# A change to a kernel

A Trainium2 kernel in raw Bass. Each change is traced through the code before it is run; then its result is given, and at the end why.

## The inputs

From the reference program:

~~~python
D_MODEL = 1024
BATCH = 1
SEQ = 256
DEPTH = 2
N_A_LAYERS = DEPTH // 2
N_B_LAYERS = DEPTH - N_A_LAYERS
CONV_WIDTH = 31
DIFF_HEADS = 8
DIFF_HEAD_DIM = 64
DIFF_V_DIM = 2 * DIFF_HEAD_DIM
ROT_DIM = DIFF_HEAD_DIM // 4
ROPE_THETA = 500000.0
Q_BLOCK = 128
MEM_TOKENS = 256
MEM_HEADS = 4
MEM_HEAD_DIM = D_MODEL // MEM_HEADS
FFN_HIDDEN = -(-(8 * D_MODEL) // (3 * 256)) * 256
RMS_EPS = 1e-6
LN_EPS = 1e-5
SUBLN_EPS = 1e-5
DEPTH_2 = 1
HEAD_DIM = 64
N_HEADS = D_MODEL // HEAD_DIM
NSA_HEADS = N_HEADS // 2
SWA_HEADS = N_HEADS - NSA_HEADS
NSA_KV = 2
NSA_GROUP = NSA_HEADS // NSA_KV
SWA_KV = 2
SWA_GROUP = SWA_HEADS // SWA_KV
MIX_WIDTH = (NSA_HEADS + SWA_HEADS) * HEAD_DIM
SWA_WINDOW = 128
NSA_WINDOW = 512
CMP_LEN = 32
CMP_STRIDE = 16
CMP_HIDDEN = 256
SLC_BLOCK = 64
SLC_TOPK = 16
NSA_BRANCHES = 3
BAND_QBLOCK = 128
SLC_QCHUNK = 64
D_FF = 2816
CONV_WIDTH_2 = 3
ROPE_THETA_2 = 10000.0
NEG = -1e30
BIG = 1e9
IN_WIDTH = int(sum(IN_SIZES))
def setup_inputs(seed=0):
    out = dict(first_inputs(seed))
    for name, value in second_inputs(seed + 1).items():
        if name != "x":
            out[name + "_2"] = value
    return out
def setup_inputs(seed=0):
    import zlib
    import numpy as np
    out = dict(_drawn_inputs(seed))
    spreads = {}
    factors = {'norm_mix': 3.047,
     'norm_mem': 8.0,
     'conv_b_pw1': 4.466,
     'conv_ln_b': 3.877,
     'kv_norm': 3.374,
     'diff_lambda_q1': 3.781,
     'diff_lambda_k1': 5.542,
     'diff_lambda_q2': 2.847,
     'diff_lambda_k2': 5.1,
     'diff_subln_g': 3.686,
     'swa_sinks_2': 4.062,
     'conv_b_2': 3.345}
    for name, (base, spread) in spreads.items():
        noise = np.random.default_rng([zlib.crc32(name.encode()), seed]).standard_normal(out[name].shape)
        drawn = base * np.exp(spread * noise) if base else spread * noise
        out[name] = __import__('jax').numpy.asarray(drawn.astype(out[name].dtype))
    for name, factor in factors.items():
        out[name] = (out[name] * factor).astype(out[name].dtype)
    return out
~~~

## The kernel

This version passes the check below. Parts that the changes do not touch are left out, as marked.

~~~python
import concourse.bass as bass
from concourse import mybir
from contextlib import ExitStack, contextmanager
import math
import numpy as np
F32 = mybir.dt.float32
F32R = mybir.dt.float32r
BF16 = mybir.dt.bfloat16
I32 = mybir.dt.int32
U32 = mybir.dt.uint32
ALU = mybir.AluOpType
ACT = mybir.ActivationFunctionType
AX_X = mybir.AxisListType.X
P = 128
D = 1024
S = 256
# ... lines 17 to 29 left out
CMP_LEN, CMP_STRIDE = 32, 16
NCMP = S // CMP_STRIDE - 1
# ... lines 32 to 41 left out
PLAN = [
    ("pw1", 8, 8), ("memk", 4, 4), ("memv", 8, 8), ("pw2", 4, 4),
    ("memq0", 4, 4), ("attn_mem0", 0, 4), ("memo0", 4, 4), ("gu0", 22, 22), ("down0", 12, 4),
    ("diffk", 4, 4), ("diffq", 4, 4), ("diffv", 4, 4), ("memk1", 4, 0), ("attn_diff", 0, 8), ("diffo", 4, 4),
    ("memq1", 4, 4), ("attn_mem1", 0, 4), ("memo1", 4, 4), ("gu1", 22, 22), ("down1", 12, 4),
    ("win", 8, 8), ("winv", 2, 2), ("cmp", 4, 2), ("attn_nsa", 0, 8), ("wout", 4, 4),
# ... lines 48 to 57 left out
NTILES = {n: t for n, t, _ in PLAN}
# ... lines 59 to 123 left out
def build(nc, weights, consts, x_in, mem_in, positions, out):
    ctx = ExitStack()
    with ctx:
        def sb(name, shape, dt=F32, where=ctx):
            return where.enter_context(nc.sbuf_tensor(name, shape, dt))
        def sem(name):
            return ctx.enter_context(nc.semaphore(name))
# ... lines 131 to 152 left out
        ones = sb("ones", [P, P])
# ... lines 154 to 185 left out
        acc = [ctx.enter_context(nc.psum_tensor(f"acc{j}", [P, 2, S], F32)) for j in range(2)]
        sc = ctx.enter_context(nc.psum_tensor("sc", [P, 4, 2 * S], F32))
        tp = ctx.enter_context(nc.psum_tensor("tp", [P, 2 * S], F32))
        st = ctx.enter_context(nc.psum_tensor("st", [P, 2 * S], F32))
        tap_sums = sc[:, 0, 0:S], sc[:, 1, 0:S]
        first_acc = tp[:, :].rearrange("p (a b) -> p a b", a=2)
        second_tp = acc[1][:, :, :].rearrange("p a b -> p (a b)")
# ... lines 193 to 198 left out
        tile_done, acc_free = sem("tile_done"), sem("acc_free")
# ... lines 200 to 204 left out
        t_done, pt_ready, pv_done = sem("t_done"), sem("pt_ready"), sem("pv_done")
# ... lines 206 to 218 left out
        sq = Steps(s_sq, [("mix0", 4), ("ln", 4), ("pw2", 4), ("memo0", 4), ("down0", 4), ("attn_diff", 8), ("diffo", 4),
                          ("memo1", 4), ("down1", 4), ("attn_nsa", 8), ("wout", 4), ("post", 4), ("down2", 4)])
# ... lines 221 to 297 left out
        ATTN = {"attn_mem0": mem_units(0), "attn_diff": diff_units(), "attn_mem1": mem_units(1),
                "attn_nsa": nsa_units()}
        CMP_UNIT = 8
        U0, n_units = {}, 0
        for name, _, _ in PLAN:
# ... lines 303 to 305 left out
        CMP_UNIT += U0["attn_nsa"]
# ... lines 307 to 314 left out
        def _(sp):
# ... lines 316 to 362 left out
        def _(pool):
# ... lines 364 to 374 left out
            with pc.loop(DC + 2, 4, 2) as i:
                for b in range(2):
                    pool.wait_ge(prod_ready, 2 * i + (b - 3))
                    n = CONV_ACT[b] // 2
                    while n > 1:
# ... lines 380 to 396 left out
        def _(pe):
# ... lines 398 to 404 left out
            def late_keys(k, part):
# ... lines 406 to 411 left out
                for c in range(4 * (part % 2), 4 * (part % 2) + 4):
                    mm = pe.matmul(acc[1][:, m, :], raw[k % 2][:, c, m * P:(m + 1) * P], MEM[:, c, :],
# ... lines 414 to 416 left out
            def whole(j, name, i, per, k, turned=False, src=None):
# ... lines 418 to 424 left out
                for m in range(2):
                    o = slice(m * P, (m + 1) * P)
                    for c in range(KC):
                        w, x = src[:, c, :], MEM[:, c, :]
                        mm = pe.matmul(acc[j][:, m, :], x[:, o] if turned else w[:, o], w if turned else x,
                                       start=c == 0, stop=c == KC - 1)
                mm.then_inc(tile_done, 1)
            def columns(j, xhi, xlo, m, ks=range(KC), turned=False, first=True, last=True, to=None):
                o = slice(m * P, (m + 1) * P)
                for k in ks:
                    w, wl, x, xl = whi[j][:, k, :], wlo[j][:, k, :], xhi[:, k, :], xlo[:, k, :]
                    a, z = first and k == ks[0], last and k == ks[-1]
                    dst = (acc[j] if to is None else to)[:, m, :]
# ... lines 438 to 490 left out
            def down(name, source):
                def group(i, g, follow=False):
                    pe.wait_ge(acc_free, 2 * i + (G0[name] + g + 1))
                    for part in range(3):
                        j = (3 * g + part) % 2
                        ks = range(8 * part, min(8 * part + 8, FC))
                        tile_in(6 * i + (L0[name] + 3 * g + part))
                        for some in (ks[:4], ks[4:]):
                            if follow:
                                pe.wait_ge(s_h, h.at(source, some[-1] // 2 + 1))
                            for m in range(2):
                                for k in some:
                                    o = slice(m * P, (m + 1) * P)
                                    mm = three(acc[g][:, m, :], whi[j][:, k - 8 * part, o], wlo[j][:, k - 8 * part, o],
                                               FH[:, k, :], FL[:, k, :], m == k == 0, m == 1 and k == FC - 1)
                        mm.then_inc(tile_done, 1)
                group(0, 0, follow=True)
                group(0, 1)
                for g in range(2):
                    group(1, g)
            def norm_stats(name, src=SQ, ready=None, chunks=DC):
                if N0[name] > 0:
                    pe.wait_ge(st_used, N0[name])
                for k in range(chunks):
                    if ready:
                        ready(k)
                    mm = pe.matmul(st[:, 0:S], ones[:, :], src[:, k, :], start=k == 0, stop=k == chunks - 1)
                mm.then_inc(stat_ready, 1)
            def norm(name, before):
                norm_stats(name, SQ, lambda k: pe.wait_ge(s_sq, sq.at(before, k // 2 + 1)) if k % 2 == 0 else None)
            def to_tokens(name):
                pe.wait_ge(st_used, N0[name] + 1)
                pe.wait_ge(acc_free, G0[{"attn1": "diffk", "pre2": "win"}[name]] + 3)
                for tt in range(NT):
                    mm = pe.matmul(st[:, tt:tt + 1], R[0:1, tt * P:(tt + 1) * P], ones[0:1, 0:1], start=True, stop=True)
                mm.then_inc(tokens_ready, 1)
            def group_stats(name, g):
                norm_name, columns_of = {"attn_diff": ("sub", lambda slot: slot), "attn_nsa": ("out2", lambda slot: slot // 4)}[name]
                slot = [u["slot"] for u in ATTN[name] if u["group"] == g][0] - (Q_SLOT if name == "attn_nsa" else 0)
                pe.wait_ge(s_sq, sq.at(name, g + 1))
                if g == 0:
                    pe.wait_ge(st_used, N0[norm_name])
                for tt in range(NT):
                    col = 2 * columns_of(slot) + tt
                    mm = pe.matmul(st[:, col:col + 1], SQ[:, slot, tt * P:(tt + 1) * P], ones[:, 0:1],
                                   start=g == tt == 0, stop=g == 7 and tt == NT - 1)
                if g == 7:
                    mm.then_inc(stat_ready, 1)
            def spread(name, jobs):
                pe.wait_ge(rt_ready, RT[name] + 1)
                for col, dst in jobs:
                    mm = pe.matmul(dst, rt[:, RT[name], col:col + 1].broadcast_to((P, P)), ident, start=True, stop=True)
                mm.then_inc(spread_ready, 1)
            def cmp_scores(n):
                banks = [sc[:, 2 * (n % 2) + m, 0:P].rearrange("p (c t k) -> p c t k", c=4, t=2) for m in range(2)]
                for c in range(4):
                    for qt in range(NT):
                        for m in range(2):
                            r = slice(64 * m, 64 * m + 64)
                            pe.matmul(banks[m][:, c, qt, 0:NCMP], A[r, Q_SLOT + c, qt * P:(qt + 1) * P], KCm[r, 0:NCMP],
                                      start=c == qt == 0, stop=False)
                for qt in range(NT):
                    for m in range(2):
                        mask = cmask_b[:, 16 * qt:16 * qt + NCMP].unsqueeze(1).broadcast_to((P, 4, NCMP))
                        mm = pe.matmul(banks[m][:, :, qt, 0:NCMP], ident_b[:, :], mask, start=False, stop=qt == NT - 1)
                return mm
            def nsa_scores(u, n):
                nk, qt, c = u["keys"], u["qt"], u["c"]
                dst = [two_branches(sc[:, 2 * (n % 2) + m, :], nk) for m in range(2)]
                for m in range(2):
                    r = slice(64 * m, 64 * m + 64)
                    pe.matmul(dst[m], A[r, Q_SLOT + c, qt * P:(qt + 1) * P], A[r, KS_SLOT:KS_SLOT + 2, 0:nk], start=True, stop=False)
                for m in range(2):
                    mm = pe.matmul(dst[m][:, :, nk - P:nk], ident_b[:, :], causal_b[:, :].unsqueeze(1).broadcast_to((P, 2, P)),
                                   start=False, stop=True)
                return mm
            def nsa_values(u):
                qt, c = u["qt"], u["c"]
                for b in range(2):
                    for kt in range(qt + 1):
                        for m in range(2):
                            r = slice(64 * m, 64 * m + 64)
                            pe.matmul(acc[0][r, 0, qt * P:(qt + 1) * P], V2[:, kt, b * P + 64 * m:][:, 0:64],
                                      PT[:, b, m * S + kt * P:][:, 0:P], start=b == kt == 0, stop=False)
                for m in range(2):
                    r = slice(64 * m, 64 * m + 64)
# ... lines 577 to 582 stand in the diff
                ends = {u["group"]: k for k, u in enumerate(units)}
                for s in range(len(units) + 3):
                    if s in steps:
                        steps[s]()
                    if s < len(units):
                        u, n = units[s], u0 + s
                        if n >= 2:
                            pe.wait_ge(exp_done, n - 1)
                        if u["kind"] == "cmp":
                            mm = cmp_scores(n)
                        elif u["kind"] == "nsa":
                            mm = nsa_scores(u, n)
                        for m, (products, masks) in enumerate(u.get("S", ())):
                            dst = sc[:, 2 * (n % 2) + m, :]
                            for k, (q, key) in enumerate(products):
                                mm = pe.matmul(dst[:, 0:u["keys"]], q, key, start=k == 0,
                                               stop=k == len(products) - 1 and not masks)
                        for m, (products, masks) in enumerate(u.get("S", ())):
                            dst = sc[:, 2 * (n % 2) + m, :]
                            for k, (mask, c0, w) in enumerate(masks):
                                mm = pe.matmul(dst[:, c0:c0 + w], ident_b[:, :], mask if w < P else mask[:, :],
                                               start=False, stop=k == len(masks) - 1)
# ... lines 605 to 610 stand in the diff
                        if u["kind"] == "cmp":
                            for qt in range(NT):
                                for m in range(2):
                                    mm = pe.transpose(tp[:, (2 * qt + m) * P:(2 * qt + m + 1) * P],
                                                      PC[:, qt, m, :, :].rearrange("p c k -> p (c k)"), ident)
                        elif u["kind"] == "nsa":
                            for b, bank in enumerate((tp[:, :], second_tp)):
                                for kt in range(u["qt"] + 1):
                                    for m in range(2):
                                        mm = pe.transpose(bank[:, m * S + kt * P:][:, 0:P],
                                                          EW[:, n % 2, m, b * u["keys"] + kt * P:][:, 0:P], ident)
                        for m, c0, w, to in u.get("T", ()):
                            mm = pe.transpose(tp[0:w, to:to + P], E[:, n % 3, m, c0:c0 + w], ident)
                        mm.then_inc(t_done, 1)
# ... lines 625 to 630 stand in the diff
                            mm = nsa_values(u)
                        for (rows, c0, w), v, (kn, p0, pw), first, last in u.get("PV", ()):
                            dst = acc[g % 2 if "mem" in name else 0][:, :, :].rearrange("p a b -> p (a b)")
                            mm = pe.matmul(dst[rows, c0:c0 + w], v, PT[0:kn, n % 2, p0:p0 + pw], start=first, stop=last)
# ... lines 635 to 641 stand in the diff
                    group_stats(name, summed)
                    summed += 1
            stage("pw1", Hhi, Hlo, source="x0", norm_name="mix0")
            pe.wait_ge(mem_loaded, 16)
            with loop(pe, 2) as i:
                for j in range(2):
                    whole(j, "memk", i, 2, j)
            def value_tile(k):
                whole(k % 2, "memv", 0, 8, k, turned=True, src=held[k % 2] if k >= 6 else None)
            def mean_of(chunks):
                for k in chunks:
                    pe.wait_ge(conv_done, 1 + k + 1)
                    mm = pe.matmul(st[:, 0:S], ones[:, :], UC[:, k, :], start=k == 0, stop=k == DC - 1)
                return mm
            for k in (0, 1, 2):
                value_tile(k)
            pe.wait_ge(st_used, N0["ln_mu"])
            mean_of(range(5))
            value_tile(3)
            mean_of((5, 6))
            value_tile(4)
            mean_of((7,)).then_inc(stat_ready, 1)
            value_tile(5)
            pe.wait_ge(squares_summed, SUMMED.index("ln_var") + 1)
            norm_stats("ln_var", chunks=2)
            for k in (6, 7):
                value_tile(k)
            stage("pw2", Ohi, Olo, source="ln")
            pe.wait_ge(consts_ready, 1)
            for layer, before in ((0, "pw2"), (1, "diffo")):
                stage(f"memq{layer}", Hhi, Hlo, source=before, norm_name=f"mem{layer}")
                pe.wait_ge(acc_free, G0[f"attn_mem{layer}"] + 2)
                attention(f"attn_mem{layer}")
                stage(f"memo{layer}", Ohi, Olo, source=f"attn_mem{layer}")
                stage(f"gu{layer}", Hhi, Hlo, source=f"memo{layer}", norm_name=f"ffn{layer}")
                down(f"down{layer}", f"gu{layer}")
                if layer == 1:
                    break
                stage("diffk", Hhi, Hlo, source="down0", norm_name="attn1")
                stage("diffq", H2hi, H2lo)
                to_tokens("attn1")
                stage("diffv", Hhi, Hlo, turned=True)
                pe.wait_ge(acc_free, G0["attn_diff"] + 2)
                pe.wait_ge(rot_used, ROT0["win"])
                attention("attn_diff", between={0: (0, 0), 1: (0, 1), 2: (0, 2), 3: (0, 3), 5: (1, 0), 7: (1, 1), 9: (1, 2), 11: (1, 3),
                                                13: (2, 0), 15: (2, 1), 17: (2, 2), 18: (2, 3)})
                for part in range(4):
                    late_keys(3, part)
                pe.wait_ge(late_free, 4)
                spread("sub", [(2 * hd + tt, sc[:, hd // 2, (hd % 2) * S + tt * P:][:, 0:P])
                               for hd in range(DIFF_HEADS) for tt in range(NT)])
                stage("diffo", Ohi, Olo, source="sub")
            stage("win", Hhi, Hlo, source="down1", norm_name="pre2")
            to_tokens("pre2")
            stage("winv", Hhi, Hlo, turned=True)
            for kv in range(2):
                pe.wait_ge(s_h, h.at("z", kv + 1))
                pe.wait_ge(acc_free, G0["cmp"] + kv + 1)
                for part in range(2):
                    tile_in(L0["cmp"] + 2 * kv + part)
                    for k in range(KC):
                        z = [FHf[:, (2 * kv + l) * 480 + (8 * part + k) * ROWS:][:, 0:ROWS] for l in range(2)]
                        mm = three(acc[kv][0:ROWS, 0, :], z[0], z[1], whi[part][:, k, :], wlo[part][:, k, :],
                                   part == k == 0, part == 1 and k == KC - 1)
                    mm.then_inc(tile_done, 1)
            def turn_hidden():
                pe.wait_ge(hid_ready, 2)
                pe.wait_ge(st_used, N0["pre2"] + 1)
                for kv in range(2):
                    for m in range(2):
                        mm = pe.transpose(st[:, (2 * kv + m) * 64:][:, 0:ROWS], SG[0:ROWS, kv, m * P:(m + 1) * P],
                                          C("ident")[0:ROWS, 0:ROWS])
                mm.then_inc(hid_turned, 1)
            def compressed():
                pe.wait_ge(hid_copied, 1)
                for hd in range(2):
                    for m in range(2):
                        pe.matmul(st[64 * hd:64 * hd + 64, S:S + NCMP], C("cmp_w2", 64 * m, 64),
                                  HCm[:, 0, m, hd, 0:NCMP], start=m == 0, stop=m == 1)
                for hd in range(2):
                    for m in range(2):
                        for c in range(4):
                            mm = pe.matmul(st[32 * c:32 * c + 32, S + P + 64 * hd:][:, 0:64], HCm[:, 1, m, hd, :],
# ... lines 725 to 727 left out
            pe.wait_ge(acc_free, G0["attn_nsa"] + 2)
            attention("attn_nsa", {3: turn_hidden, 5: compressed, 8: lambda: pe.wait_ge(cmp_ready, 1)})
# ... lines 730 to 736 left out
        def _(act):
# ... lines 738 to 794 left out
            def as_it_is(name, k):
                at = ROT_SLOT[name] + 2 * k
                act.wait_ge(tile_done, T0[name] + k + 1)
                src = first_acc if k == 0 and name != "diffq" else acc[k % 2][:, :, :]
# ... lines 799 to 808 left out
            def late_keys(k):
                act.wait_ge(tile_done, T0["memk1"] + k + 1)
                act.activation(pair(MKV, DC + 2 * k), acc[1][:, :, :], ACT.Copy).then_inc(late_free, 1)
# ... lines 812 to 842 left out
            def attention(name, steps={}):
                units, u0 = ATTN[name], U0[name]
                def copy_probabilities(u, n):
# ... lines 846 to 858 left out
                    if u["kind"] in ("mem", "diff") or u["keys"] == S:
                        w = max(to for *_, to in u["T"]) + P
# ... lines 861 to 864 left out
                for s in range(len(units) + 5):
# ... lines 866 to 894 left out
                    if s >= 5 and units[s - 5]["last"]:
# ... lines 896 to 899 left out
                        else:
                            slot = units[s - 5]["slot"]
                            to = slot - (Q_SLOT if name == "attn_nsa" else 0)
# ... lines 903 to 957 left out
            def key_tile(k):
                act.wait_ge(tile_done, T0["memk"] + k + 1)
                act.activation(pair(MKV, 2 * k), acc[k % 2][:, :, :], ACT.Copy).then_inc(acc_free, 1)
            def value_tile(k):
                act.wait_ge(tile_done, T0["memv"] + k + 1)
                act.activation(pair(MKV, 2 * DC + 2 * k), acc[k % 2][:, :, :], ACT.Copy).then_inc(acc_free, 1)
# ... lines 964 to 1001 left out
            for layer in range(2):
# ... lines 1003 to 1012 left out
                attention("attn_diff", {5: lambda: late_keys(0), 12: lambda: late_keys(1)})
# ... lines 1014 to 1041 left out
            attention("attn_nsa")
# ... lines 1043 to 1048 left out
        def _(dve):
# ... lines 1050 to 1082 left out
            def inverse_root(name, n, div, eps, dst, times=None, between=None):
                dve.wait_ge(stat_ready, N0[name] + 1)
                v, y, a = (nw[:, q, 0:n] for q in range(3))
                if times is None:
                    dve.tensor_scalar(v, st[:, 0:n], 1.0 / div, eps, op0=ALU.mult, op1=ALU.add).then_inc(st_used, 1)
                    dve.wait_ge(st_used, N0[name] + 1)
                else:
                    dve.scalar_tensor_tensor(out=v, in0=st[:, 0:n], scalar=1.0 / div, in1=times, op0=ALU.mult, op1=ALU.mult)\
# ... lines 1091 to 1116 left out
            def residual(name, per, outs, last_stage=False):
                for start, stop in ([(0, 2)] if not last_stage else [(0, 1), (1, 2)]):
                    with loop(dve, stop, start) as i:
                        for g in range(2):
# ... lines 1121 to 1127 left out
                            if name in ("wout", "down2"):
                                dve.tensor_copy(pair(M2, c), acc[g][:, :, :]).then_inc(acc_free, 1)
# ... lines 1130 to 1133 left out
                            elif name == "pw2":
                                dve.scalar_tensor_tensor(out=pair(X, c)[:, 0, :], in0=acc[g][:, 0, :], scalar=col("b_pw2", c),
                                                         in1=pair(X, c)[:, 0, :], op0=ALU.add, op1=ALU.add)
                                dve.scalar_tensor_tensor(out=pair(X, c)[:, 1, :], in0=acc[g][:, 1, :], scalar=col("b_pw2", c + 1),
                                                         in1=pair(X, c)[:, 1, :], op0=ALU.add, op1=ALU.add).then_inc(acc_free, 1)
                            else:
                                dve.tensor_tensor(out=pair(X, c), in0=acc[g][:, :, :], in1=pair(X, c), op=ALU.add)\
# ... lines 1141 to 1170 left out
            def times_r(dst, j, first=False):
                src = first_acc if first else acc[j][:, :, :]
# ... lines 1173 to 1272 left out
            def attention(name, steps={}):
                units, u0 = ATTN[name], U0[name]
                def copy_out(s):
                    if 4 <= s < len(units) + 4 and units[s - 4]["last"]:
                        n, g = u0 + s - 4, units[s - 4]["group"]
                        a = acc[(G0[name] + g) % 2 if "mem" in name else 0]
# ... lines 1279 to 1347 left out
            dve.memset(ones[:, :], 1.0)
# ... lines 1349 to 1391 left out
            def pw1_tile(t):
                tile("pw1", 0, 8, t)
                dst, src = (TU, acc[1]) if t % 2 else (TG, acc[0] if t else first_acc)
# ... lines 1395 to 1435 left out
            for p in range(4):
                u = pair(UC, 2 * p)
                ins = dve.scalar_tensor_tensor(out=u, in0=both(st[:, 0:S]), scalar=-1.0 / D, in1=u, op0=ALU.mult, op1=ALU.add)
# ... lines 1439 to 1469 left out
            def to_tokens(name):
                dve.wait_ge(tokens_ready, RT[name] - 1)
                link(dve.tensor_copy(rt[:, RT[name], 0:NT], st[:, 0:NT]))
            def values(name, dst, norm_name):
                to_tokens(norm_name)
                for start, stop in ((0, 1), (1, 2)):
                    with loop(dve, stop, start) as i:
                        for j in range(2):
                            tile(name, i, 2, j)
                            for tt in range(NT):
                                ins = dve.tensor_scalar(dst(i, j, tt), acc[j][:, tt, :], rt[:, RT[norm_name], tt:tt + 1], None, op0=ALU.mult)
# ... lines 1481 to 1484 left out
            for layer in range(2):
# ... lines 1486 to 1505 left out
                attention("attn_diff")
# ... lines 1507 to 1509 left out
                dve.wait_ge(acc_free, G0["attn_diff"] + 8 + 2)
# ... lines 1511 to 1539 left out
            out_acc(dve.tensor_tensor(out=A[:, VC_SLOT:VC_SLOT + 2, :], in0=acc[1][:, :, :], in1=both(R[:, :]), op=ALU.mult))
            ahead("win", 0, 8, 7)
            dve.wait_ge(rot_used, ROT0["win"] + 1)
            for kv, slot0 in enumerate((KC_SLOT, VC_SLOT)):
# ... lines 1544 to 1559 left out
                for tt in range(NT):
                    ins = dve.tensor_scalar(V2[:, tt, kv * S:(kv + 1) * S], acc[kv][:, tt, :], rt[:, RT["pre2"], tt:tt + 1],
# ... lines 1562 to 1571 left out
            for kv in range(2):
                ahead("cmp", 0, 4, 2 * kv)
                tile("cmp", 0, 4, 2 * kv + 1)
                out_acc(dve.tensor_copy(TG[0:ROWS, kv, 2:2 + S], acc[kv][0:ROWS, 0, :]))
                ahead("cmp", 0, 4, 2 * kv + 1)
            def copy_hidden():
                dve.wait_ge(hid_turned, 1)
                dve.memset(SG[:, :, :], 0.0)
                four = st[:, 0:S].rearrange("p (a b c) -> p a b c", a=2, b=2)
# ... lines 1581 to 1583 left out
            def compressed():
                dve.wait_ge(cmp_mm, 1)
                dve.tensor_copy(KCm[:, 0:NCMP], st[:, S:S + NCMP])
                dve.tensor_copy(VCm[:, :], st[:, S + P:2 * S]).then_inc(cmp_ready, 1)
            dve.wait_ge(s_taken, taken.at("gates"))
            attention("attn_nsa", {4: copy_hidden, 6: compressed})
            norm_columns("out2", 4, D // 2, RMS_EPS)
            dve.wait_ge(spread_ready, RT["out2"] + 1)
            dve.wait_ge(acc_free, G0["attn_nsa"] + 8 + 2)
# ... lines 1593 to 1679 left out
def packed_constants(w, rows):
# ... lines 1681 to 1716 left out
    ends = np.arange(NCMP) * CMP_STRIDE + CMP_LEN - 1
    for tt in range(NT):
        cm[:, tt, :NCMP] = np.where(ends[None, :] <= (tt * P + p)[:, None], 0, NEG)
# ... lines 1720 to 1726 left out
    return np.concatenate([parts[name] for name, _ in CONSTS], 1)
# ... lines 1728 to 1743 left out
~~~

## The check

Each version is built for the chip and then run in the instruction-level simulator with its race detector on. The run must end, and the outputs must be finite and agree with the reference within bounds. A version can fail by a data race, a semaphore race, a deadlock, NaN or inf, wrong values, a read of memory that it has not written, or a refusal by the build. The simulator fills memory that was never written with NaN and refuses most reads of bytes that still belong to an earlier tile.

## Change 1, to the kernel above

~~~diff
--- before.py
+++ after.py
@@ -577,6 +577,10 @@
                     mm = pe.matmul(acc[0][r, 0, qt * P:(qt + 1) * P], VCm[32 * c:32 * c + 32, 64 * m:64 * m + 64],
                                    CT[32 * c:32 * c + 32, (2 * qt + m) * P:(2 * qt + m + 1) * P], start=False, stop=True)
                 return mm
+            CMP_STEP, LAST_STEP = 9, 18
+            def meanwhile(n):
+                for _ in range(n):
+                    pe.matmul(st[:, S:S + P], ones[:, :], ones[:, :], start=True, stop=True)
             def attention(name, steps={}, between={}):
                 units, u0 = ATTN[name], U0[name]
                 summed = 8 if "mem" in name else 0
@@ -605,6 +609,8 @@
                         mm.then_inc(s_done, 1)
                     if 2 <= s < len(units) + 2:
                         u, n = units[s - 2], u0 + s - 2
+                        if name == "attn_nsa" and CMP_STEP <= s < LAST_STEP:
+                            meanwhile(4)
                         pe.wait_ge(p_ready, n + 1)
                         if n >= 1:
                             pe.wait_ge(pt_ready, n)
@@ -625,6 +631,8 @@
                     if s >= 3 and units[s - 3]["kind"] != "cmp":
                         u, n = units[s - 3], u0 + s - 3
                         g = G0[name] + u["group"]
+                        if name == "attn_nsa" and CMP_STEP <= s < LAST_STEP:
+                            meanwhile(3)
                         pe.wait_ge(pt_ready, n + 1)
                         pe.wait_ge(acc_free, g + (1 if "mem" in name else 2))
                         if u["kind"] == "nsa":
@@ -635,7 +643,7 @@
                         mm.then_inc(pv_done, 1)
                     if s in between:
                         late_keys(*between[s])
-                    if summed < 8 and s >= ends[summed] + 7 and (name == "attn_diff" or s > 10):
+                    while summed < 8 and s >= ends[summed] + 7 and (name == "attn_diff" or s >= LAST_STEP):
                         group_stats(name, summed)
                         summed += 1
                 while summed < 8:
~~~

### Trace

1. Hunks in order.
 - Hunk 1 adds `CMP_STEP, LAST_STEP = 9, 18` and `meanwhile(n)`, which issues n matmuls of `ones` by `ones` into `st[:, S:S + P]` (columns 256..383), each with `start=True, stop=True` and no semaphore.
 - Hunk 2 calls `meanwhile(4)` ahead of the `p_ready` wait, for attn_nsa at s = 9..17.
 - Hunk 3 calls `meanwhile(3)` ahead of the `pt_ready` wait, same steps, inside the non-cmp branch.
 - Hunk 4 turns the `if` before `group_stats` into a `while`, and moves the attn_nsa bound from `s > 10` to `s >= LAST_STEP`.

2. Operand legality. `ones` is `sb("ones", [P, P])`, fp32 in SBUF, filled by `dve.memset(ones[:, :], 1.0)`. It is already the stationary operand of `norm_stats`, and a moving operand of `group_stats` through `ones[:, 0:1]`, long before attn_nsa. Output is 128 partitions by 128 fp32 columns. `st` is `[P, 2 * S]` fp32, 2048 bytes, exactly one bank. The write ends at column 383 of 512. No new allocation.

3. What does `start=True` do to the rest of `st`? The Trainium skill's PSUM page says such a matmul clears the written bits of the whole 2 KiB bank over the quadrants it writes, not the data. All four quadrants are touched, so any sum in `st` still open would be overwritten by its next matmul. `group_stats` has such a sum: `start=g == tt == 0`, with columns `2 * (slot // 4) + tt`, so several groups add into one column. Under the old bound it ran from s = 11, which would interleave with the new matmuls. The new placement decides.

4. Placement by hand. `CMP_UNIT = 8` is offset by `U0["attn_nsa"]`; the unit list itself is left out. Its shape from the constants is 8 sliding units, one cmp unit and 8 nsa units, 17 in all, but the argument does not need that number. For s = 9..17 the condition `s >= LAST_STEP` is false, so no `group_stats` issues. At s = 18 and later both `meanwhile` guards are false. The trailing `while summed < 8` comes after the loop. If the loop ended sooner, that trailing loop would still follow every `meanwhile`. Thus every filler precedes g = 0, whose first matmul clears the bank's bits, and nothing clears them afterwards. The sums survive.

5. Are earlier contents of `st` still wanted at s = 9? `turn_hidden` at s = 3 puts transposes in columns 0..255; DVE's `copy_hidden` reads them. `compressed` at s = 5 writes columns S.. and S+P.., which `meanwhile` overwrites at S..S+P. DVE reads both: `tensor_copy(KCm..., st[:, S:S + NCMP])` then `tensor_copy(VCm..., st[:, S + P:2 * S]).then_inc(cmp_ready, 1)`. PE runs `lambda: pe.wait_ge(cmp_ready, 1)` at the head of s = 8. DVE is strict FIFO and the increment sits on the later read, so both reads, and `copy_hidden` before them, lie behind that wait. First filler is at s = 9, later on the same PE queue.

6. Other readers of the bank in s = 9..17? DVE's pre2 statistics are covered by `st_used` in `turn_hidden`; its token copy precedes `compressed` in DVE order; the gates work is awaited by `dve.wait_ge(s_taken, taken.at("gates"))` before DVE attention. Several lines of the DVE and ACT attention bodies are left out; the printed lines show no `st` access there. The next printed consumer is `norm_columns("out2", ...)`, after attention. `meanwhile` and `group_stats` are both PE writes, completing in program order.

7. Could delaying the sums block something? `stat_ready` is raised only at g = 7, as before, and printed consumers stand after attention. With ends 1, 3, 5, 7, 10, 12, 14, 16, s = 18 issues groups 0..4, s = 19 group 5, and the tail 6 and 7. Each still satisfies `s >= ends[summed] + 7`, so each `s_sq` wait comes no earlier in PE's stream than before. `SQ` is indexed by slot, so a late read meets no printed overwrite within attention.

8. attn_diff with the `while`: distinct groups end at distinct units, and s rises by one, so with ascending ends each group is met at ends + 7 exactly, one per step, as with `if`. For mem, `summed = 8` stops the loop before `ends[8]` is looked up; the same guard applies after group 7.

9. Neighbours: fillers precede waits and touch no `sc`, `tp` or `acc` bank, so open sums there keep their bits. No `then_inc` moves.

10. Weighing: no failure found. The riskiest access is the first filler at s = 9 over compressed keys in `st`; `pe.wait_ge(cmp_ready, 1)` at s = 8 closes it, and `s >= LAST_STEP` protects the sums. Unseen attention lines leave a small residue. The forecast is a pass.

Verdict before the run: it passes the check (chance of passing: 90 in 100).

### Result

The version passed the check. It also gave the right result on a Trainium2 chip.

## Why change 1 passed

A near version failed with a data race:

~~~text
PsumBankConflict: PSUM bank conflict (core 0): DVE READ(acc0) and the earlier PE WRITE(acc0) both use PSUM bank 0, partitions 0-31, and nothing orders them: the earlier instruction is PE instruction #6512 and engine DVE is only synchronized with PE instructions through #6504.
Prior Instruction I-5462 :  PE Matmult out=[dt.float32@acc0_set+256:[[512, 128], [1, 128]]] in=[dt.float32@ones_set:[[128, 128], [1, 128]], dt.float32@ones_set:[[128, 128], [1, 128]]] start_tensor_calc=True stop_tensor_calc=True tile_size=(128, 128) tile_position=(0, 0) 
[cut]
~~~

From that version to this one:

~~~diff
--- before.py
+++ after.py
@@ -578,8 +578,8 @@
                                    CT[32 * c:32 * c + 32, (2 * qt + m) * P:(2 * qt + m + 1) * P], start=False, stop=True)
                 return mm
-            CMP_STEP = 9
+            CMP_STEP, LAST_STEP = 9, 18
             def meanwhile(n):
                 for _ in range(n):
-                    pe.matmul(acc[0][:, 1, 0:P], ones[:, :], ones[:, :], start=True, stop=True)
+                    pe.matmul(st[:, S:S + P], ones[:, :], ones[:, :], start=True, stop=True)
             def attention(name, steps={}, between={}):
                 units, u0 = ATTN[name], U0[name]
@@ -610,5 +610,5 @@
                     if 2 <= s < len(units) + 2:
                         u, n = units[s - 2], u0 + s - 2
-                        if name == "attn_nsa" and s >= CMP_STEP:
+                        if name == "attn_nsa" and CMP_STEP <= s < LAST_STEP:
                             meanwhile(4)
                         pe.wait_ge(p_ready, n + 1)
@@ -632,5 +632,5 @@
                         u, n = units[s - 3], u0 + s - 3
                         g = G0[name] + u["group"]
-                        if name == "attn_nsa" and s >= CMP_STEP:
+                        if name == "attn_nsa" and CMP_STEP <= s < LAST_STEP:
                             meanwhile(3)
                         pe.wait_ge(pt_ready, n + 1)
@@ -644,5 +644,5 @@
                     if s in between:
                         late_keys(*between[s])
-                    if summed < 8 and s >= ends[summed] + 7 and (name == "attn_diff" or s > 10):
+                    while summed < 8 and s >= ends[summed] + 7 and (name == "attn_diff" or s >= LAST_STEP):
                         group_stats(name, summed)
                         summed += 1
~~~

The easiest place to break is `st`, the one-bank PSUM tensor that the filler matmuls now write. Before them, DVE reads `st` twice for the compressed keys and values, the second with `.then_inc(cmp_ready, 1)`. PE takes `pe.wait_ge(cmp_ready, 1)` at step 8, and the first filler comes at step 9, so those reads are over. After them, `group_stats` sums several groups into shared columns of the same bank. By the Trainium skill's PSUM page, a matmul with `start=True` clears the written bits of the whole bank in the quadrants it writes, so a filler between two groups would make the next one overwrite instead of add. `CMP_STEP <= s < LAST_STEP` and `s >= LAST_STEP` keep every filler before group 0.

The near version put the fillers in `acc[0][:, 1, 0:P]`. Its message names such a write, `acc0_set+256` from `ones_set` by `ones_set`, against a DVE read of acc0 in bank 0 that knows PE only through #6504, not #6512. The message does not give the DVE line; likely it is the read in `copy_out`, whose `a` is `acc[0]` for attn_nsa. The wait of that read is not printed; if it is on the attention products, it does not cover a filler issued after them. The rule, from the message and that page, is that two engines on one bank and quadrant must be ordered. Moving the target to `st` removes that pair.

The trace in hindsight. Steps 4 and 5 decided it: no filler falls inside the sums, and the `cmp_ready` wait covers the earlier reads.

Step 8 is false in "each group is met at ends + 7 exactly". The loop's last s is `len(units) + 2`, while the last unit's group ends at `len(units) - 1`, giving `len(units) + 6`. That group falls to the trailing loop, as before.

Step 4's unit list and step 7's ends rest on left-out lines; given those ends, the counts agree: groups 0 to 4 at step 18, 5 at 19, then 6 and 7. Step 7 is false in "Each still satisfies `s >= ends[summed] + 7`": with those ends groups 6 and 7 would need steps 21 and 23, past the last step 19, and the trailing loop issues them without that test. They stood there before the change too, so the step's conclusion holds. Step 6 rested on unseen DVE and ACT lines; the simulator's pass settles that doubt for its race detector, and the chip run gave the right result.

To carry over. When filler matmuls with `start=True` are added to a PSUM bank, check which engine's reads of that bank are ordered with them, and that no sum in the bank is open while they run.
